# Reworked pipeline of the paired fp16 input projections: earlier scales and sums, packed weight halves, and result rows rotated between odd and even conv pairs

A Trainium2 kernel in Tile, reviewed for correctness before it was run.

## The reference

~~~python
import jax, jax.numpy as jnp
from jax import lax
import numpy as np
D_MODEL = 1024
BATCH = 1
SEQ = 128
DEPTH = 1
DEC_BATCH = 1
DEC_SEQ = 512
PAST_LEN = 128
GRID_W = 64
N_HEADS = 16
N_KV_HEADS = 4
HEAD_DIM = 64
ATT_WIDTH = N_HEADS * HEAD_DIM
KV_WIDTH = N_KV_HEADS * HEAD_DIM
CONV_WIDTH = D_MODEL
CONV_K = 3
D_FF = 2816
Q_BLOCK = 128
ROPE_THETA = 10000.0
AXIS_DIM = HEAD_DIM // 2
N_ADA = 6
EPS = 1e-6
IN_SPLITS = (ATT_WIDTH, KV_WIDTH, KV_WIDTH, CONV_WIDTH, CONV_WIDTH, CONV_WIDTH, D_MODEL, D_MODEL)
IN_WIDTH = 3 * CONV_WIDTH + ATT_WIDTH + 2 * KV_WIDTH + 2 * D_MODEL
kernel_name = "hybrid_diffusion_prefix_gqa_shortconv_step"
def rms_norm(x, g):
    xf = x.astype(jnp.float32)
    y = xf * lax.rsqrt(jnp.mean(xf * xf, axis=-1, keepdims=True) + EPS)
    return (y * g.astype(jnp.float32)).astype(x.dtype)
def dwconv3(x, w):
    xp = jnp.pad(x, ((0, 0), (1, 1), (0, 0)))
    return w[0] * xp[:, :-2] + w[1] * xp[:, 1:-1] + w[2] * xp[:, 2:]
def axial_rope_tables(n):
    rows = n // GRID_W
    row = jnp.repeat(jnp.arange(rows, dtype=jnp.float32), GRID_W)
    col = jnp.tile(jnp.arange(GRID_W, dtype=jnp.float32), rows)
    inv = jnp.power(ROPE_THETA, -jnp.arange(0, AXIS_DIM, 2, dtype=jnp.float32) / AXIS_DIM)
    ang_r = row[:, None] * inv[None, :]
    ang_c = col[:, None] * inv[None, :]
    return (jnp.cos(ang_r), jnp.sin(ang_r), jnp.cos(ang_c), jnp.sin(ang_c))
def _rotate(xh, cos, sin):
    half = xh.shape[-1] // 2
    x1, x2 = xh[..., :half], xh[..., half:]
    c = cos[None, :, None, :]
    s = sin[None, :, None, :]
    return jnp.concatenate([x1 * c - x2 * s, x1 * s + x2 * c], axis=-1)
def apply_axial_rope(x, tabs):
    cr, sr, cc, sc = tabs
    xf = x.astype(jnp.float32)
    out = jnp.concatenate([_rotate(xf[..., :AXIS_DIM], cr, sr), _rotate(xf[..., AXIS_DIM:], cc, sc)], axis=-1)
    return out.astype(x.dtype)
def block_attention(q, k, v):
    B, N, H, D = q.shape
    KV = k.shape[2]
    G = H // KV
    qb_len = Q_BLOCK if N % Q_BLOCK == 0 else N
    nb = N // qb_len
    scale = D ** -0.5
    qb = q.reshape(B, nb, qb_len, KV, G, D).transpose(1, 0, 2, 3, 4, 5)
    def one_block(qblk):
        s = jnp.einsum('bqkgd,btkd->bkgqt', qblk, k).astype(jnp.float32) * scale
        p = jax.nn.softmax(s, axis=-1).astype(v.dtype)
        return jnp.einsum('bkgqt,btkd->bqkgd', p, v)
    o = lax.map(one_block, qb)
    return o.transpose(1, 0, 2, 3, 4, 5).reshape(B, N, H * D)
def mixer(u, p, rope_tabs, ctx_k, ctx_v):
    B, N, _ = u.shape
    z = u @ p["w_in"]
    idx = np.cumsum(np.array(IN_SPLITS))[:-1].tolist()
    q, k, v, b_gate, c_gate, x_in, g_att, g_conv = jnp.split(z, idx, axis=-1)
    q = rms_norm(q.reshape(B, N, N_HEADS, HEAD_DIM), p["q_norm"])
    k = rms_norm(k.reshape(B, N, N_KV_HEADS, HEAD_DIM), p["k_norm"])
    v = v.reshape(B, N, N_KV_HEADS, HEAD_DIM)
    if rope_tabs is None:
        q_used, keys, vals = q, k, v
    else:
        q_used = apply_axial_rope(q, rope_tabs)
        keys = jnp.concatenate([ctx_k.astype(k.dtype), apply_axial_rope(k, rope_tabs)], axis=1)
        vals = jnp.concatenate([ctx_v.astype(v.dtype), v], axis=1)
    att = block_attention(q_used, keys, vals) @ p["w_att_out"]
    conv = (b_gate * dwconv3(c_gate * x_in, p["conv_w"])) @ p["w_conv_out"]
    merged = jax.nn.sigmoid(g_att) * att + jax.nn.sigmoid(g_conv) * conv
    return merged @ p["w_o"], k, v
def conv_ffn(u, p):
    up = dwconv3(u @ p["w_up"], p["conv_ffn"])
    g, val = jnp.split(up, 2, axis=-1)
    return (jax.nn.silu(g) * val) @ p["w_down"]
def trunk_layer(h, ada, p, rope_tabs, ctx_k, ctx_v):
    sh1, sc1, g1, sh2, sc2, g2 = jnp.split(ada, N_ADA, axis=-1)
    u = rms_norm(h, p["g_pre1"]) * (1 + sc1) + sh1
    mo, k, v = mixer(u, p, rope_tabs, ctx_k, ctx_v)
    h = h + g1 * rms_norm(mo, p["g_post1"])
    u = rms_norm(h, p["g_pre2"]) * (1 + sc2) + sh2
    h = h + g2 * rms_norm(conv_ffn(u, p), p["g_post2"])
    return h, k, v
def setup_inputs(seed: int = 0) -> dict:
    key = jax.random.key(seed)
    ks = jax.random.split(key, 24)
    f32 = jnp.float32
    nrm = lambda k, shape, s: (jax.random.normal(k, shape, f32) * s)
    gain = lambda k, shape: 1.0 + 0.05 * jax.random.normal(k, shape, f32)
    return {
        "x_prompt": nrm(ks[0], (BATCH, SEQ, D_MODEL), 1.0),
        "x_sample": nrm(ks[1], (DEC_BATCH, DEC_SEQ, D_MODEL), 1.0),
        "cache_k": nrm(ks[2], (DEC_BATCH, DEPTH, PAST_LEN, N_KV_HEADS, HEAD_DIM), 1.0),
        "cache_v": nrm(ks[3], (DEC_BATCH, DEPTH, PAST_LEN, N_KV_HEADS, HEAD_DIM), 1.0),
        "c": nrm(ks[4], (DEC_BATCH, D_MODEL), 1.0),
        "c_ctx": nrm(ks[5], (D_MODEL,), 1.0),
        "w_ada": nrm(ks[6], (DEPTH, D_MODEL, N_ADA * D_MODEL), 0.5 * D_MODEL ** -0.5),
        "b_ada": nrm(ks[7], (DEPTH, N_ADA * D_MODEL), 0.01),
        "g_pre1": gain(ks[8], (DEPTH, D_MODEL)),
        "g_post1": gain(ks[9], (DEPTH, D_MODEL)),
        "g_pre2": gain(ks[10], (DEPTH, D_MODEL)),
        "g_post2": gain(ks[11], (DEPTH, D_MODEL)),
        "w_in": nrm(ks[12], (DEPTH, D_MODEL, IN_WIDTH), D_MODEL ** -0.5),
        "q_norm": gain(ks[13], (DEPTH, HEAD_DIM)),
        "k_norm": gain(ks[14], (DEPTH, HEAD_DIM)),
        "w_att_out": nrm(ks[15], (DEPTH, ATT_WIDTH, D_MODEL), ATT_WIDTH ** -0.5),
        "conv_w": nrm(ks[16], (DEPTH, CONV_K, CONV_WIDTH), CONV_K ** -0.5),
        "w_conv_out": nrm(ks[17], (DEPTH, CONV_WIDTH, D_MODEL), CONV_WIDTH ** -0.5),
        "w_o": nrm(ks[18], (DEPTH, D_MODEL, D_MODEL), D_MODEL ** -0.5),
        "w_up": nrm(ks[19], (DEPTH, D_MODEL, 2 * D_FF), D_MODEL ** -0.5),
        "conv_ffn": nrm(ks[20], (DEPTH, CONV_K, 2 * D_FF), CONV_K ** -0.5),
        "w_down": nrm(ks[21], (DEPTH, D_FF, D_MODEL), D_FF ** -0.5),
    }
def reference(x_prompt, x_sample, cache_k, cache_v, c, c_ctx, w_ada, b_ada, g_pre1, g_post1, g_pre2, g_post2,
              w_in, q_norm, k_norm, w_att_out, conv_w, w_conv_out, w_o, w_up, conv_ffn, w_down):
    rope_tabs = axial_rope_tables(x_sample.shape[1])
    h_p = x_prompt
    h_s = x_sample
    new_ks = []
    new_vs = []
    for i in range(DEPTH):
        p = {
            "g_pre1": g_pre1[i], "g_post1": g_post1[i], "g_pre2": g_pre2[i], "g_post2": g_post2[i],
            "w_in": w_in[i], "q_norm": q_norm[i], "k_norm": k_norm[i], "w_att_out": w_att_out[i],
            "conv_w": conv_w[i], "w_conv_out": w_conv_out[i], "w_o": w_o[i],
            "w_up": w_up[i], "conv_ffn": conv_ffn[i], "w_down": w_down[i],
        }
        ada_ctx = (jax.nn.silu(c_ctx) @ w_ada[i] + b_ada[i])[None, None, :]
        ada_lat = (jax.nn.silu(c) @ w_ada[i] + b_ada[i])[:, None, :]
        h_p, k_ctx, v_ctx = trunk_layer(h_p, ada_ctx, p, None, None, None)
        new_ks.append(k_ctx)
        new_vs.append(v_ctx)
        h_s, _, _ = trunk_layer(h_s, ada_lat, p, rope_tabs, cache_k[:, i], cache_v[:, i])
    new_k = jnp.stack(new_ks, axis=1)
    new_v = jnp.stack(new_vs, axis=1)
    return (h_p, h_s, new_k, new_v)
_drawn_inputs = setup_inputs
def setup_inputs(seed=0):
    import zlib
    import numpy as np
    out = dict(_drawn_inputs(seed))
    spreads = {}
    factors = {'cache_k': 8.0,
     'cache_v': 8.0,
     'b_ada': 3.529,
     'g_post1': 3.463,
     'g_pre2': 2.903,
     'g_post2': 3.943,
     'q_norm': 8.0}
    for name, (base, spread) in spreads.items():
        noise = np.random.default_rng([zlib.crc32(name.encode()), seed]).standard_normal(out[name].shape)
        drawn = base * np.exp(spread * noise) if base else spread * noise
        out[name] = __import__('jax').numpy.asarray(drawn.astype(out[name].dtype))
    for name, factor in factors.items():
        out[name] = (out[name] * factor).astype(out[name].dtype)
    return out
~~~

## The kernel before

This version passed the check below.

Parts that the change does not touch are left out, as marked.

~~~python
import math
import re
from contextlib import ExitStack
import numpy as np
import concourse.bass as bass
import concourse.tile as tile
from concourse import mybir
from concourse.masks import make_identity
from concourse._compat import with_exitstack
F32 = mybir.dt.float32
F32R = mybir.dt.float32r
F16 = mybir.dt.float16
BF16 = mybir.dt.bfloat16
I32 = mybir.dt.int32
AF = mybir.ActivationFunctionType
ALU = mybir.AluOpType
AX = mybir.AxisListType
D = 1024
KT = 8
NCTX = 128
NTOK = 640
NT = 5
HD = 64
NH = 16
NKV = 4
DFF = 2816
NJ = DFF // 128
HALF = NTOK // 2
NCOL = 644
NACT = NCOL - 2
PARTS = (((0, 128, 1), (128, 320, 130)), ((0, 320, 322),))
NRING = 4
FLAG = 3
DLAG = 4
EPS = 1e-6
O_K, O_V, O_B, O_C, O_X, O_GA, O_GC = 1024, 1280, 1536, 2560, 3584, 4608, 5632
OFF = 192
BLKS = ((0, 320), (320, 640))
ZB = 4
XB = 4
WARM = 32
SEGS = ((0, NCTX), (NCTX, NTOK))
PLAN = """
# ... lines 44 to 84 left out
POOL_WAY = "11111111111111111111111101111100"
# ... lines 86 to 101 left out
def trunk_layer(ctx, tc, x_prompt, x_sample, cache_k, cache_v, c, c_ctx, w_ada, b_ada, g_pre1, g_post1, g_pre2,
# ... lines 103 to 105 left out
    V, S, G, PE = nc.vector, nc.scalar, nc.gpsimd, nc.tensor
# ... lines 107 to 115 left out
    const = ctx.enter_context(tc.tile_pool(name="const", bufs=1))
    wp = ctx.enter_context(tc.tile_pool(name="wp", bufs=3))
    ra = ctx.enter_context(tc.tile_pool(name="ra", bufs=1))
    dp = ctx.enter_context(tc.tile_pool(name="dp", bufs=1, space=bass.MemoryType.DRAM))
    early = ExitStack()
    ps = early.enter_context(tc.tile_pool(name="ps", bufs=1, space=bass.MemoryType.PSUM))
    single = ExitStack()
    psa = single.enter_context(tc.tile_pool(name="psa", bufs=1, side="right", space=bass.MemoryType.PSUM))
    turn = [0, 0]
    cnt = [0]
    def nm(s):
        cnt[0] += 1
        return f"{s}_{cnt[0]}"
    def region(pool, tag, shape, dtype, name):
        return pool.tile([128] + shape, dtype, tag=tag, name=name)
# ... lines 131 to 140 left out
    def ps2():
        turn[0] += 1
        return ps.tile([128, 1024], F32, tag=f"s2{turn[0] % 3}", name=nm("s2"), bufs=1)
    def ps1():
        turn[1] += 1
        return psa.tile([128, 512], F32, tag=f"s1{turn[1] % 2}", name=nm("s1"), bufs=1)
# ... lines 147 to 151 left out
    def raw_tile():
        return wp.tile([128, 1024], F32, tag="raw", name=nm("raw"), bufs=3)
# ... lines 154 to 159 left out
    def split(raw):
        n = raw.shape[1]
        hi = wp.tile([128, 1024], F32R, tag="whi", name=nm("whi"), bufs=3)
        lo = wp.tile([128, 1024], F32R, tag="wlo", name=nm("wlo"), bufs=3)
# ... lines 164 to 205 left out
    ident = const.tile([128, 128], F32, name="ident")
    make_identity(nc, ident)
    sel = const.tile([128, 32], F32, name="sel")
    V.reduce_sum(sel, ident.rearrange("p (j c) -> p c j", c=32), axis=AX.X)
    sel2 = const.tile([128, 4], F32, name="sel2")
    V.reduce_sum(sel2.rearrange("p (a c) -> p a c", a=2), ident.rearrange("p (a h c) -> p a c h", a=2, h=2)[:, :, 0:2, :], axis=AX.X)
    mhalf = const.tile([128, 8], F32, name="mhalf")
    G.memset(mhalf, -0.5)
    s32 = const.tile([128, 32 * KT + 30], F32, name="s32")
    G.memset(s32, 0.0)
    svec = s32[:, 0:32 * KT].rearrange("p (k c) -> p k c", c=32)
    feat = const.tile([128, 104], F32, name="feat")
    F_B, F_PRE1, F_PRE2, F_CONV = 16, 64, 72, 80
    scsh = const.tile([128, KT, 4], F32, name="scsh")
    mod = const.tile([128, 2, 2, KT], F32, name="mod")
    ones = const.tile([128, 32], F32, name="ones")
    G.memset(ones, 1.0)
    bct = dp.tile([32, 128], F32, name="bct")
    sht = dp.tile([12, 128], F32, name="sht")
    hd = dp.tile([NT, 128, D], F32, name="hd")
    actd = dp.tile([NJ, 128, NACT], F32, name="actd")
    actl = dp.tile([NJ, 128, NACT], F32, name="actl")
    UH = region(ra, "r0", [KT, NTOK], F32R, "UH")
    UL = region(ra, "r1", [KT, NTOK], F32R, "UL")
    def rstd_of(ssq, n, inv, pool):
        var = pool.tile([128, n], F32, tag=f"var{n}", name=nm("var"), bufs=NT)
        r = pool.tile([128, n], F32, tag=f"rstd{n}", name=nm("rstd"), bufs=NT)
# ... lines 233 to 292 left out
    gp = gates.enter_context(tc.tile_pool(name="gp", bufs=1, side="right"))
    gate0 = gp.tile([128, NTOK], F32, name="gate0")
    atts = ExitStack()
    kvp_ = atts.enter_context(tc.tile_pool(name="kv", bufs=1))
    fixed = ctx.enter_context(ExitStack())
    fixed.enter_context(tc.manual_schedule(engines={mybir.EngineType.PE, mybir.EngineType.Activation, mybir.EngineType.DVE}))
    with tc.tile_pool(name="pro", bufs=2) as pro, tc.manual_schedule(engines={mybir.EngineType.SP}):
        warm = pro.tile([128, 1], F32, name="warm", bufs=1)
# ... lines 301 to 304 left out
        def load_rows(srcs, eng):
            rows = pro.tile([72, 128], F32, tag="rows", name=nm("rows"), bufs=2)
# ... lines 307 to 313 left out
        GROUPS = ((0,), (1,), (2, 3), (4, 5), (6,), (7,))
        JOINT = (0, 3, 4, 5)
        araws = {}
        def araw_tile():
            return pro.tile([128, 1024], F32, tag="araw", name=nm("araw"), bufs=4)
# ... lines 319 to 325 left out
        XT = region(ra, "r3", [NT, D], F32, "XT")
# ... lines 327 to 345 left out
        def square(t):
            junk = pro.tile([128, D], F32, tag="junk", name=nm("junk"), bufs=1)
            ssq = pro.tile([128, 1], F32, tag="ssq", name=nm("ssq"), bufs=NT)
            S.activation(junk, XT[:, t, :], AF.Square, accum_out=ssq)
            rs[t] = rstd_of(ssq, 1, 1.0 / D, pro)
        def normal(t):
            xns[t] = pro.tile([128, D], F32, tag="xn", name=nm("xn"), bufs=XB)
# ... lines 353 to 388 left out
        def ada1_copy(g, a=0, b=2):
            if a == 0:
                es[g] = pro.tile([128, 256], F32, tag="e", name=nm("e"))
# ... lines 392 to 414 left out
        def modulate(f, a=0, b=NTOK, between=()):
            if a == 0:
                us[f] = pro.tile([128, NTOK], F32, tag="u", name=nm("u"))
# ... lines 418 to 436 left out
        KH = kvp_.tile([128, NKV, NTOK], F32R, name="KH")
        KL = kvp_.tile([128, NKV, NTOK], F32R, name="KL")
        KCH = kvp_.tile([128, NKV, 128], F32R, name="KCH")
        KCL = kvp_.tile([128, NKV, 128], F32R, name="KCL")
        VV = kvp_.tile([128, 6, 256], F32, name="VV")
# ... lines 442 to 482 left out
        whi, wlo = (wp.tile([128, 1024], F32R, tag=x, name=nm(x), bufs=3)[:, 0:512] for x in ("whi", "wlo"))
# ... lines 484 to 522 left out
        for f in range(2, KT):
# ... lines 524 to 528 left out
            if f == 2:
# ... lines 530 to 540 left out
                both = [kvp_.tile([128, 9, HD], F32, name=x) for x in ("tabq", "tabk")]
# ... lines 542 to 576 left out
    AH = Halves(NTOK, F32R, "AH")
    AL = region(ra, "r3", [KT, NTOK], F32R, "AL")
# ... lines 579 to 589 left out
    SHIFT = 15
    works = []
    def work(name, eng, do, after=(), rooms=()):
        works.append(Work(name, eng, do, list(after), list(rooms)))
        return works[-1]
    def also(w, eng, do):
        w.ways.append((eng, do))
        return w
# ... lines 598 to 619 left out
    with tc.tile_pool(name="att", bufs=1) as at:
        def slots(tag, n, shape, dtype=F32):
            return [at.tile([128] + shape, dtype, name=f"{tag}{i}") for i in range(n)]
        def any_of(tag, n):
            return [((tag, i),) for i in range(n)]
        NE, NP_, NT_, NZ, NX, NF, NQ = 2, 5, 6, 3, 3, 3, 4
        ES, PS, PT = slots("E", NE, [NTOK]), slots("P", NP_, [2 * NTOK], F16), slots("PT", NT_, [10, 128], F16)
        ZS, XS, FS, QS = slots("Z", NZ, [260]), slots("X", NX, [256]), slots("QF", NF, [256]), slots("QT", NQ, [2, 2, 128], F32R)
        rq = at.tile([128, NKV * NT, 4], F32, name="rq")
        rk = at.tile([128, NT, 4], F32, name="rk")
        ssqs = at.tile([128, 4, 4], F32, name="ssqs")
        marks = at.tile([128, 8, 12], F32, name="marks")
        vrow = at.tile([128, 256], F32, name="vrow")
        vcol = at.tile([128, 8], F32, name="vcol")
        backs = at.tile([128, 2], F32, name="backs")
        some = at.tile([128, 128], BF16, name="some")
# ... lines 636 to 638 left out
        warm = at.tile([128, 1], F32, name="warm")
        for z in ZS:
            V.memset(z.rearrange("p (h d) -> p h d", h=4)[:, :, HD:HD + 1], EPS)
        VH = VV.rearrange("p s c -> p (s c)").bitcast(F16).rearrange("p (w s c) -> p w s c", w=2, s=6)
        held = {}
        def area(i):
            if i not in held:
                held[i] = ps.tile([128, 1024], F32, tag=f"s2{i}", name=nm("s2"), bufs=1)
            return held[i]
        def bank_of(i):
            if i < 6:
                return area(i // 2)[:, i % 2 * 512:i % 2 * 512 + 512]
            if i not in held:
                held[i] = psa.tile([128, 512], F32, tag=f"s1{i - 6}", name=nm("s1"), bufs=1)
# ... lines 653 to 655 left out
        AREAS = [(("B", 2 * i), ("B", 2 * i + 1)) for i in range(3)]
        ANY = [(("B", 6),), (("B", 7),)] + AREAS
# ... lines 658 to 674 left out
        def cut(u, pos, early=True):
            made = {}
            old = users_of.get(u - 3, [])
            def hi():
                raw = state["raw"][u]
                made["x"] = (raw,) + tuple(wp.tile([128, 1024], F32R, tag=x, name=nm(x), bufs=3) for x in ("whi", "wlo"))
# ... lines 681 to 816 left out
        LOADS = [("u", u) for u in range(10, 20)]
# ... lines 818 to 855 left out
        HOST = 2
# ... lines 857 to 864 left out
        for n, (g, t, pi) in enumerate(steps):
# ... lines 866 to 953 left out
            def pv(g=g, t=t, pi=pi, pvr=pvr, trs=trs, vc_=vc_, mk=mk):
                p = at_bank(pvr)
                for i in range(2) if t == 0 else (pi,):
                    for h in range(2):
                        c = 8 + 2 * i + h if t == 0 else 8 + h
                        PE.matmul(p[64 * h:64 * h + 64, 256 + 128 * i:384 + 128 * i], mk[:, c:c + 1].broadcast_to((128, 64)), ident,
                                  start=True, stop=True, tile_position=(0, 64 * h), skip_group_check=True)
                ks = ((0, 5),) if t == 0 else tuple((k, k) for k in range(5))
                for i in range(2) if t == 0 else (pi,):
                    for k, s in ks:
                        for m, (w, part) in enumerate(((0, 0), (0, 1), (1, 0))):
                            for h in range(2):
                                src = slot(PT, trs[0])[:, 4 * part + 2 * i + h, :] if t == 0 else slot(PT, trs[h])[:, 5 * part + k, :]
                                PE.matmul(p[64 * h:64 * h + 64, i * 128:i * 128 + 128], VH[:, w, s, vc_], src, start=k == 0 and m == 0,
                                          stop=k == ks[-1][0] and m == 2, tile_position=(0, 64 * h), skip_group_check=True)
            pvs.append(work(f"pv{n}", "PE", pv, [x[0] for x in pts[n]] + invs + v_ready, [pvr] + trs))
            if pi in (None, 1):
# ... lines 971 to 993 left out
        for blk in range(3):
            pz = Room(banks(6, 7))
            c0, c1 = 256 * blk, min(256 * blk + 256, NTOK)
            for c in range(4):
                def gate(c=c, c0=c0, c1=c1, pz=pz):
                    p = at_bank(pz, c1 - c0)
                    for k in (2 * c, 2 * c + 1):
                        mm3_loose(p, *state["cut"][16].at(k), UH[:, k, c0:c1], UL[:, k, c0:c1], k == 0, k == KT - 1)
                glast = work(f"gate0 {blk}.{c}", "PE", gate, cut_lo[16] + [glast], [pz])
                users_of.setdefault(16, []).append(glast)
            work(f"gate0 out {blk}", "ACT", lambda c0=c0, c1=c1, pz=pz: S.activation(gate0[:, c0:c1], at_bank(pz, c1 - c0), AF.Copy),
                 [glast], [pz])
        g1 = Room(AREAS)
        scored = [w for w in works if w.name == f"s{len(steps) - 1}"]
        for blk, (b0, b1) in enumerate(BLKS):
            for c in range(4):
                def gate(c=c, b0=b0, b1=b1):
                    for k in (2 * c, 2 * c + 1):
                        mm3_loose(area_of(g1)[:, OFF + b0:OFF + b1], *state["cut"][17].at(k), UH[:, k, b0:b1], UL[:, k, b0:b1], k == 0, k == KT - 1)
                glast = work(f"gate1 {blk}.{c}", "PE", gate, cut_lo[17] + [glast] + scored, [g1])
                users_of.setdefault(17, []).append(glast)
# ... lines 1015 to 1022 left out
    rb = ctx.enter_context(tc.tile_pool(name="rb", bufs=1))
    MA = region(rb, "r4", [KT, NTOK], F32, "MA")
    S.activation(MA[:, KT - 2, :], gate0, AF.Sigmoid)
    gates.close()
    sm_ = ctx.enter_context(tc.tile_pool(name="sm", bufs=2))
    S.activation(MA[:, KT - 1, :], gate1[:, OFF:OFF + NTOK], AF.Sigmoid)
    single.close()
    pools = [ctx.enter_context(tc.tile_pool(name="pa", bufs=1, side="right", space=bass.MemoryType.PSUM))]
    def bank(i):
        if i >= 2 and len(pools) == 1:
            early.close()
            pools.append(ctx.enter_context(tc.tile_pool(name="pb", bufs=1, space=bass.MemoryType.PSUM)))
        return pools[i >= 2].tile([128, 512], F32, tag=f"b{i}", name=nm(f"b{i}"))
    cut, raws, pair, TT = {}, {}, {}, {}
    def hi_of(key, raw, to=None):
        n = raw.shape[1]
        if to is None:
            to = tuple(wp.tile([128, 1024], F32R, tag=x, name=nm(x), bufs=3)[:, :n] for x in ("whi", "wlo"))
        cut[key] = (raw, *to)
        S.activation(to[0], raw, AF.Copy)
    def lo_of(key):
        raw, hi, lo = cut[key]
        V.tensor_tensor(out=lo, in0=raw, in1=hi.bitcast(F32), op=ALU.subtract)
    def block(out, key, half, right, start, stop):
# ... lines 1047 to 1049 left out
        for k in range(4):
            ws = slice(k * 128, (k + 1) * 128)
            for n, (p, q) in enumerate(((wh, th), (wh, tl), (wl, th))):
                PE.matmul(out, p[:, ws], q[:, k, :], start=start and k == 0 and n == 0, stop=stop and k == 3 and n == 2,
                          skip_group_check=True)
    def temp(tag):
        return sm_.tile([128, HALF], F32, tag=tag, name=nm(tag), bufs=1)
    def copied(j, tag, b, n=HALF):
        t = pair[j, tag] = temp(tag)[:, 0:n]
        S.activation(t, pair[j][b], AF.Copy)
    def added(dst, j, tag, b):
        V.tensor_tensor(out=dst, in0=pair[j][b], in1=pair.pop((j, tag)), op=ALU.add)
    def minus(out, a, b):
# ... lines 1063 to 1065 left out
    RIGHT = {"A11": "B11", "A12": "B21", "S2": "T2", "S1": "T1", "S3": "T3", "S4": "B22", "A22": "T4"}
    PLACE = {"A11": (0, 0), "A12": (0, 1), "S1": (1, 0), "S2": (1, 1), "S3": (2, 0), "S4": (2, 1), "A22": (3, 0)}
    HT = NTOK // 2
    WA = rb.tile([128, 4 * NTOK], F32, tag="r7a", name="WA")
    WB = rb.tile([128, 3328], F32, tag="r7b", name="WB")
    MS = WB[:, 2 * NTOK:2 * NTOK + 2048]
    ROWS = [WA[:, i * NTOK:(i + 1) * NTOK] for i in range(4)] + [WB[:, i * NTOK:(i + 1) * NTOK] for i in range(4)]
    for i in range(2):
        for h in range(2):
            TT[f"wB{i + 1}{h + 1}"] = tuple(x[:, 4 * i:4 * i + 4, h * HT:(h + 1) * HT] for x in (UH, UL))
    SHARED = {"r5a": ("T1", "T2"), "r5b": ("T3", "T4"), "r6a": ("B11", "B21"), "r6b": ("B22",)}
    fp16s = {}
    scal = sm_.tile([128, 4 * 24], F32, name="scal", bufs=1)
    C1, C1INV, SSQ, MINUS = (scal[:, 90 + i:91 + i] for i in range(4))
    G.memset(MINUS, -1.0)
    MAGIC = float(0x5f3759df + (14 << 23))
    def total_of(p, sums):
        for i, a in enumerate(sums):
            PE.matmul(p[:, 400:402], a.broadcast_to((128, 128)), ones[:, 0:2], start=i == 0, stop=i == len(sums) - 1, skip_group_check=True)
    def scale_of(out, p):
        V.tensor_scalar(out=out.bitcast(I32), in0=p[:, 400:401].bitcast(I32), scalar1=-0.5, scalar2=MAGIC, op0=ALU.mult, op1=ALU.add)
    def quad(x, i):
        return x[:, i * 4 * HT:(i + 1) * 4 * HT].rearrange("p (k c) -> p k c", k=4)
    Xa, Xb, Xc, Xd = quad(WA, 0), quad(WA, 1), quad(WB, 0), quad(WB, 1)
    def whole(out, name):
        hi, lo = TT["w" + name]
        V.tensor_tensor(out=out, in0=hi.bitcast(F32), in1=lo.bitcast(F32), op=ALU.add)
    def right_of(name, x):
        tag = next(t for t, names in SHARED.items() if name in names)
        i = SHARED[tag].index(name)
        if tag not in fp16s:
            fp16s[tag] = rb.tile([128, 2, 2, 4 * HT], F16, tag=tag, name=f"M{tag}")
        z = fp16s[tag][:, i].rearrange("p i (k c) -> p i k c", k=4)
        hi, lo = TT["m" + name] = (z[:, 0], z[:, 1])
        S.activation(hi, x, AF.Copy, scale=C1)
        V.scalar_tensor_tensor(out=lo, in0=x, scalar=C1, in1=hi, op0=ALU.mult, op1=ALU.subtract)
    making = [
# ... lines 1103 to 1107 left out
    def plain_gemm(n, hi, lo, xh, xl):
        outs = []
        for h, (b0, b1) in enumerate(BLKS):
            outs.append(bank((2 * n + h) % 8)[:, 0:HT])
            for k in range(KT):
                ws = slice(k * 128, (k + 1) * 128)
                mm3(outs[h], hi[:, ws], lo[:, ws], xh.at(k)[:, b0:b1], xl[:, k, b0:b1], k == 0, k == KT - 1)
        return outs
    PAIRS = [("GA", i) for i in range(1, 4)] + [(x, i) for i in range(4) for x in "CXB"] + [("GC", i) for i in range(4)]
    NP = len(PAIRS)
    AT = {"GA": O_GA, "C": O_C, "X": O_X, "B": O_B, "GC": O_GC}
    ROWS_OF = {"C": 0, "X": 1, "B": 2}
    def mrows(m):
        x, i = PAIRS[m]
        r = ROWS_OF[x] if x in ROWS_OF else (i - 1 if x == "GA" else i)
        return ROWS[2 * r], ROWS[2 * r + 1]
    def col_load(key, w, c0):
        raw = raws[key] = raw_tile()
        nc.sync.dma_start(raw.rearrange("p (k c) -> p k c", c=128), w[:, c0:c0 + 128].rearrange("(k p) c -> p k c", p=128))
    rawp = {}
    def mload(m):
        if not rawp:
            rawp["r0"], rawp["r1"] = (region(ra, f"r{i}", [5, 1024], F32, f"RAWM{i}") for i in range(2))
        x, i = PAIRS[m]
        for h in range(2):
            raws["m", m, h] = both_raw(m)[:, h, :]
            o = AT[x] + (2 * i + h) * 128
            nc.sync.dma_start(raws["m", m, h].rearrange("p (k c) -> p k c", c=128), w_in[:, o:o + 128].rearrange("(k p) c -> p k c", p=128))
    def both_raw(m):
        i = m % 3
        return rawp[("r0", "r0", "r1")[i]][:, (0, 2, 0)[i]:(0, 2, 0)[i] + 2, :]
    def vload(n):
        col_load(("v", n), w_conv_out, n * 128)
    def msquare(m):
        junk = fp16s["r6b"][:, 1].rearrange("p i c -> p (i c)").bitcast(BF16)[:, 0:2048]
        S.activation(junk, both_raw(m).rearrange("p i c -> p (i c)"), AF.Square, accum_out=SSQ)
    def dscale(m):
        return scal[:, m:m + 1]
    def unscale(m, sign=1):
        return scal[:, 24 + m:25 + m] if sign > 0 else scal[:, 48 + m:49 + m]
    def mscale(m, p):
        scale_of(dscale(m), p)
        x = PAIRS[m][0]
        G.tensor_scalar(out=unscale(m), in0=dscale(m), scalar1=C1, scalar2=None, op0=ALU.mult)
        G.tensor_tensor(out=unscale(m), in0=unscale(m), in1=MINUS, op=ALU.pow)
        if x in "XB":
            G.tensor_tensor(out=unscale(m), in0=unscale(m), in1=unscale(m - 1), op=ALU.mult)
        if x not in "CX":
            G.tensor_tensor(out=unscale(m, -1), in0=unscale(m), in1=MINUS, op=ALU.mult)
    def msums(m):
        a1, a2 = raws["m", m, 0], raws["m", m, 1]
        s1, s2, s3, s4 = (MS[:, i * 512:(i + 1) * 512] for i in range(4))
# ... lines 1160 to 1165 left out
    def mhi(m, part):
        src = {0: raws["m", m, 0], 1: MS[:, 0:1024], 2: MS[:, 1024:2048], 3: raws["m", m, 1][:, 512:1024]}[part]
        n = src.shape[1]
        to = tuple(wp.tile([128, 1024], F16, tag=x, name=nm(x), bufs=3)[:, :n] for x in ("whi", "wlo"))
        cut["m", m, part] = (src, *to)
        S.activation(to[0], src, AF.Copy, scale=dscale(m))
    def mlo(m, part):
        raw, hi, lo = cut["m", m, part]
        V.scalar_tensor_tensor(out=lo, in0=raw, scalar=dscale(m), in1=hi, op0=ALU.mult, op1=ALU.subtract)
    def vcut(j):
        hi_of(("v", j), raws["v", j])
        lo_of(("v", j))
    def mix(m, extra):
        d0, d1 = mrows(m)
        nxt = m + 1 if m + 1 < NP else None
        full = [bank((3 * m + i) % 8) for i in range(3)]
        pair["m", m] = tuple(x[:, 0:HT] for x in full)
        def step(x):
            b = 1 if x == "A12" else 2 if x in ("S1", "S4") else 0
            part, half = PLACE[x]
            block(pair["m", m][b], ("m", m, part), half, "m" + RIGHT[x], x in ("A11", "A12", "S1"), True)
        def more(i):
            for f in extra.get(i, ()):
                f()
        if m:
            mix_last(m - 1)
        mlo(m, 1)
        more(0)
        step("A11")
        copied(("m", m), "p1", 0, HT)
        more(1)
        step("A12")
        mhi(m, 2)
        added(d0[:, 0:HT], ("m", m), "p1", 1)
        mlo(m, 2)
        if nxt:
            msquare(nxt)
        more(2)
        step("S2")
        copied(("m", m), "u2", 0, HT)
        more(3)
        step("S1")
        if nxt:
            total_of(full[1], [SSQ])
        copied(("m", m), "p5", 2, HT)
        mhi(m, 3)
        adds = msums(nxt) if nxt else None
        if nxt:
            adds[0]()
        more(4)
        step("S3")
        if nxt:
            mscale(nxt, full[1])
        added(d1[:, HT:], ("m", m), "p5", 0)
        mlo(m, 3)
        if m + 3 < NP:
            mload(m + 3)
        if m + 2 >= NP:
            vload(2 * (m + 2 - NP))
        if nxt:
            mhi(nxt, 0)
            mlo(nxt, 0)
            adds[1]()
        else:
            vcut(0)
        more(5)
        step("S4")
        if nxt:
            mhi(nxt, 1)
        added(d0[:, HT:], ("m", m), "u2", 2)
        if nxt:
            adds[2]()
        if m + 2 >= NP:
            vload(2 * (m + 2 - NP) + 1)
        more(6)
        step("A22")
    def mix_last(m):
        S.activation(mrows(m)[1][:, 0:HT], pair["m", m][0], AF.Copy)
    def times(out, a, b, sign=1.0):
        if isinstance(sign, float) and sign == 1.0:
            V.tensor_tensor(out=out, in0=a, in1=b, op=ALU.mult)
        else:
            V.scalar_tensor_tensor(out=out, in0=a, scalar=sign, in1=b, op0=ALU.mult, op1=ALU.mult)
    acc = WB[:, 3200:3328]
    lent_ada = rb.tile([128, 2, 1024], F32, tag="r6b", name="ada")
    for i in range(2):
        ada2_load(KT + i, lent_ada[:, i])
    for j in range(KT):
# ... lines 1254 to 1257 left out
        if j == 0:
            for i, x in enumerate((scsh[:, :, 0:2], scsh[:, :, 2:4])):
                S.activation(scal[:, 72 + 16 * 0:88].rearrange("p (k c) -> p k c", c=2), x, AF.Square, scale=(8.0 * 2 ** 2.5, 2 ** 0.5)[i],
                             accum_out=(SSQ, C1INV)[i])
        elif j == 1:
            p = bank(4)
            total_of(p, [SSQ, C1INV])
            scale_of(C1, p)
        elif j == 4:
            for m in range(3):
                mload(m)
        elif j == 6:
            msquare(0)
        elif j == 7:
            p = bank(0)
            total_of(p, [SSQ])
            adds = msums(0)
            adds[0]()
            mscale(0, p)
            mhi(0, 0)
            mlo(0, 0)
            adds[1]()
            mhi(0, 1)
            adds[2]()
        outs = plain_gemm(j, *unit.parts, AH, AL)
        for out, (b0, b1) in zip(outs, BLKS):
            if j < 2:
                times(MA[:, j, b0:b1], out, MA[:, KT - 2 + j, b0:b1])
            else:
                S.activation(MA[:, j, b0:b1], out, AF.Copy)
        if j == 1:
            V.tensor_copy(acc, ada2_mm((KT, KT + 1), bank((2 * j + 4) % 8)))
        elif j == 2:
            shift_fold(acc, bank((2 * j + 4) % 8))
    BH = Halves(NTOK, F32R, "BH")
    BL = region(ra, "r3", [KT, NTOK], F32R, "BL")
    def taps_of(i):
        return [feat[:, F_CONV + d * KT + i:F_CONV + d * KT + i + 1] for d in range(3)]
    def conv_tap(y, p, i, d):
        w = taps_of(i)[d]
        for a, b in SEGS:
            o, r = ((a + 1, b), (a, b - 1))[:: 1 if d == 0 else -1]
            V.scalar_tensor_tensor(out=y[:, o[0]:o[1]], in0=p[:, r[0]:r[1]], scalar=w, in1=y[:, o[0]:o[1]], op0=ALU.mult, op1=ALU.add)
    def sigma(x, m, sign=1):
        S.activation(x, x, AF.Sigmoid, scale=unscale(m, sign))
    def b_hi(i, x):
        S.activation(BH.at(i), x, AF.Copy)
    def b_lo(i, x):
        minus(BL[:, i, :], x, BH.at(i).bitcast(F32))
    XG = rawp["r1"].rearrange("p i c -> p (i c)")[:, 2048:4608]
    xaccs, xraw = [[XG[:, i * 768:i * 768 + 768]] for i in range(2)], XG[:, 1536:2304]
    SHIFTS = {(0, 4): 0, (1, 1): 1, (2, 1): 2, (15, 4): 3, (16, 1): 4, (16, 4): 5, (17, 1): 6, (17, 4): 7}
    def shift_add(k):
        for row in range(2):
            gate_add(xaccs, xraw, k, row)
        if k + 1 < KT:
            gate_load(xraw, 3, k + 1, 256)
    def shift_rows():
# ... lines 1316 to 1318 left out
        for h in range(2):
            for row in range(2):
                j, r0 = 64 * h + 32 * row, 6 * row + 3 * h
                nc.sync.dma_start(sht[r0:r0 + 3, :].rearrange("(o f) c -> o (f c)", o=1), out[j:j + 1, :])
        shr = sm_.tile([12, 128], F32, name="shr", bufs=1)
        nc.sync.dma_start(shr, sht)
# ... lines 1325 to 1331 left out
    for m, (x, i) in enumerate(PAIRS):
        ex = {}
        if m == NP - 1:
            shr = shift_rows()
        def also(slot, f, *args):
            ex.setdefault(slot, []).append(lambda: f(*args))
        before = PAIRS[m - 1] if m else (None, None)
        e, o = 2 * before[1] if m else 0, 2 * before[1] + 1 if m else 0
        if before[0] in ("GA", "GC"):
            r0, r1 = mrows(m - 1)
            also(1, sigma, r0, m - 1)
            also(1, sigma, r1, m - 1, -1)
            if before[0] == "GA":
                also(2, times, MA[:, e, :], MA[:, e, :], r0)
                also(2, times, MA[:, o, :], MA[:, o, :], r1)
        elif before[0] == "X":
            c0, c1, y0, y1 = ROWS[:4]
            also(1, times, c0, c0, y0)
            also(1, times, c1, c1, y1)
            also(1, lambda: S.activation(y0, c0, AF.Copy, scale=taps_of(e)[1]))
            also(1, lambda: S.activation(y1, c1, AF.Copy, scale=taps_of(o)[1]))
            also(1, conv_tap, y0, c0, e, 0)
            also(1, conv_tap, y0, c0, e, 2)
            also(3, conv_tap, y1, c1, o, 0)
        elif before[0] == "B":
            c0, c1, y0, y1, b0, b1 = ROWS[:6]
            also(0, conv_tap, y1, c1, o, 2)
            also(1, times, y0, b0, y0, unscale(m - 1))
            also(1, b_hi, e, y0)
            also(1, times, y1, b1, y1, unscale(m - 1, -1))
            also(2, b_hi, o, y1)
            also(2, b_lo, e, y0)
            also(3, b_lo, o, y1)
        for slot in (1, 4):
            if (m, slot) in SHIFTS:
                also(slot, shift_add, SHIFTS[m, slot])
        mix(m, ex)
    MH = [region(rb, f"r5{x}", [4, NTOK], F32R, f"MH{x}") for x in "ab"]
    ML = [region(rb, f"r6{x}", [4, NTOK], F32R, f"ML{x}") for x in "ab"]
    units += [(w_o, 2 * q, 2, 0, 512) for q in range(4)]
    mix_last(NP - 1)
    sigma(ROWS[6], NP - 1)
    sigma(ROWS[7], NP - 1, -1)
    GA0, GA1 = (region(ra, f"r{i}", [5, D], F32, f"GA{i}") for i in range(2))
    gaccs, gvec = [[GA0[:, i, :]] for i in range(2)], GA0[:, 4, :].rearrange("p (i c) -> p i c", i=2)
# ... lines 1377 to 1382 left out
    def scale_columns(p, rows):
        for c in range(4):
            PE.transpose(p[:, c * 128:(c + 1) * 128], rows[:, c * 128:(c + 1) * 128], ident)
        to, b = mod[:, 0].rearrange("p r (h c) -> p r h c", h=2), F_B + 4 * KT
        for f, op, x in ((b, ALU.add, p.rearrange("p (c h r x) -> p r h c x", h=2, r=2, x=32)[:, :, :, :, 0]), (F_PRE2, ALU.mult, to)):
            for row in range(2):
                V.tensor_tensor(out=to[:, row], in0=x[:, row], in1=feat[:, f:f + KT].rearrange("p (h c) -> p h c", h=2), op=op)
    loads = ctx.enter_context(ExitStack())
    loads.enter_context(tc.manual_schedule(engines={mybir.EngineType.SP}))
    for j in range(KT):
        if j + 1 < KT:
            vcut(j + 1)
        else:
            cut_upto(state["next"] + 1)
        if 0 < j < KT - 3:
            vload(j + 3)
        elif j:
            fetch(state["next"] + min(j - 4, 2))
        if j == 0:
# ... lines 1402 to 1410 left out
        if j == 1:
            shift_columns(shr, bank(2))
        sg = ROWS[j]
        for h, (out, (b0, b1)) in enumerate(zip(outs, BLKS)):
            times(sg[:, b0:b1], out, sg[:, b0:b1])
            if h == 0 and j:
                gate_add(gaccs, graws[j], j, 0)
        V.tensor_tensor(out=sg, in0=sg, in1=MA[:, j, :], op=ALU.add)
        for row in range(0 if j == 0 else 1, 2):
            gate_add(gaccs, graws[j], j, row)
# ... lines 1421 to 1426 left out
    WR = region(ra, "r3", [5, D], F32, "WR")
    TX = region(rb, "r4", [5, D], F32, "TX")
    r7 = [rb.tile([128, n], F32, tag=f"r7{x}", name=f"UF{x}") for n, x in ((4 * NTOK, "a"), (3328, "b"))]
    UFS = [x[:, 0:4 * NTOK].rearrange("p (k c) -> p k c", c=NTOK) for x in r7]
    rows3 = r7[1][:, 4 * NTOK:4 * NTOK + 256].rearrange("p (i c) -> p i c", i=2)
    for i, x in (("T1", "a"), ("T3", "b")):
        z = ra.tile([128, 2, 4, HALF], F32R, tag=f"r2{x}", name=f"ZB{i}")
        TT[i] = (z[:, 0], z[:, 1])
    def more_right(names, tag):
        z = ra.tile([128, 4, 4, HALF], F32R, tag=tag, name=f"ZB{tag}")
        for a, i in enumerate(names):
            TT[i] = (z[:, 2 * a], z[:, 2 * a + 1])
    QUAD = {f"{i + 1}{j + 1}": UFS[i][:, :, j * HALF:(j + 1) * HALF] for i in range(2) for j in range(2)}
    def late_right(name, tag):
        z = rb.tile([128, 2, 4, HALF], F32R, tag=tag, name=f"Z{name}")
        TT[name] = (z[:, 0], z[:, 1])
    def lent(name):
        return tuple(x.rearrange("p k c -> p (k c)")[:, :1024] for x in TT[name])
    def right_hi(name, src, a=0, b=HALF):
        S.activation(TT[name][0][:, :, a:b], QUAD[src][:, :, a:b], AF.Copy)
    def right_lo(name, src, a=0, b=HALF):
        V.tensor_tensor(out=TT[name][1][:, :, a:b], in0=QUAD[src][:, :, a:b], in1=TT[name][0][:, :, a:b].bitcast(F32), op=ALU.subtract)
    def bload(dst, which, row):
        r0 = (which * 2 + row) * KT
        nc.sync.dma_start(dst.rearrange("p (f c) -> p f c", c=128),
                          bct[r0:r0 + KT, :].unsqueeze(0).broadcast_to((128, KT, 128)))
    cffn = sm_.tile([128, 132], F32, name="cffn", bufs=1)
    cuts = ((0, 0, 88), (1, 88, 132))
# ... lines 1455 to 1466 left out
    def sq_a(t):
        ssq[t] = sm_.tile([128, 3], F32, tag="ssq", name=nm("ssq"), bufs=NT)
# ... lines 1469 to 1473 left out
    def root(t, ssum, add):
        r = roots[t] = sm_.tile([128, 1], F32, tag="root", name=nm("root"))
# ... lines 1476 to 1499 left out
    def modulated(t, hf):
        row = 1 if t == 0 else 0
        for k in range(4):
# ... lines 1503 to 1505 left out
            if k < 3 - hf:
                S.activation(dst, src, AF.Identity, scale=sc, bias=sh)
            else:
                V.tensor_scalar(out=dst, in0=src, scalar1=sc, scalar2=sh, op0=ALU.mult, op1=ALU.add)
    NPLAIN = 2
    PLAIN_BANKS = {(0, 0, 0): 7, (0, 0, 1): 0, (1, 0, 0): 1, (1, 0, 1): 2, (0, 1, 0): 5, (0, 1, 1): 3, (1, 1, 0): 6, (1, 1, 1): 4}
    RING = (7, 0, 1)
    DBANKS = (2, 3, 4, 5, 6)
    BANKS = {j: tuple(RING[(2 * (j - NPLAIN) + i) % 3] for i in range(2)) for j in range(NPLAIN, NJ)}
# ... lines 1515 to 1542 left out
    def sums(j):
        if "s" not in room:
            room["s"] = rb.tile([128, 5, 512], F32, tag="r5b", name="SUM")
        s, r = room["s"], raws[j].rearrange("p i c -> p (i c)")
        a21, a11, a12 = r[:, 0:512], r[:, 1024:1536], r[:, 1536:2048]
        return (lambda: V.tensor_tensor(out=s[:, 0:3:2, :], in0=a21.unsqueeze(1).broadcast_to((128, 2, 512)),
                                        in1=r[:, 512:1536].rearrange("p (i c) -> p i c", i=2), op=ALU.add),
                lambda: V.tensor_tensor(out=s[:, 1, :], in0=s[:, 0, :], in1=a11, op=ALU.add),
                lambda: V.tensor_tensor(out=s[:, 3, :], in0=s[:, 1, :], in1=a12, op=ALU.add))
    def left(j, part):
        r = raws[j].rearrange("p i c -> p (i c)")
        if part in (0, 3):
# ... lines 1555 to 1560 left out
    def acts(j):
        if "y" not in room:
            room["y"] = region(rb, "r7a", [4, NCOL], F32, "Y")
            room["act"] = [rb.tile([128, NRING, NACT], F32R, tag=f"r6{x}", name=f"ACT{x}") for x in "ab"]
# ... lines 1565 to 1596 left out
    def down_hi(q):
        if "wd" not in room:
            room["wd"] = rb.tile([128, 2, 1024], F32R, tag="r7b", name="WD")
# ... lines 1600 to 1726 left out
    def half_load(q):
        raw = raws["o", q] = raw_tile()
        nc.sync.dma_start(raw.rearrange("p (k c) -> p k c", c=512), w_o[q * 256:(q + 1) * 256, 512:1024].rearrange("(k p) c -> p k c", p=128))
    def half_cut(q, to=None):
        hi_of(("o", q), raws["o", q], to)
        lo_of(("o", q))
# ... lines 1733 to 1779 left out
    KORDER = (0, 1, 2, 3, 6, 7, 4, 5)
# ... lines 1781 to 1908 left out
    AL, AH = [A0[:, i, :] for i in range(3)], [A0[:, 3, :], A1[:, 0, :], A1[:, 1, :]]
    T2 = A1.rearrange("p i c -> p (i c)")[:, 4 * NACT:4 * NACT + 2048]
    A2 = ra.tile([128, 2, 2 * NACT], F32, tag="r2a", name="A2")
    AR = [A2[:, i, :] for i in range(2)]
    EX = region(rb, "r4", [NT, D], F32, "EX")
    GJ = rb.tile([128, 2560], F32, tag="r5a", name="GJ")
    G2, JK = GJ[:, 0:2048].rearrange("p (r c) -> p r c", r=2), GJ[:, 2048:2560]
    RAWS = rb.tile([128, 2560], F32, tag="r5b", name="RAWS")
    SR, TR, C22 = RAWS[:, 0:1024], RAWS[:, 1024:2048], RAWS[:, 2048:2560]
    SS, TS = {}, {2: T2}
    ssqs = sm_.tile([128, NT, 2], F32, name="ssqs", bufs=1)
    def s_room(p):
        i = p % 3
        if i not in SS:
            SS[i] = (ra, rb, rb)[i].tile([128, 2048], F32R, tag=("r2b", "r6a", "r6b")[i], name=f"SS{i}")
        return SS[i]
    def t_room(p):
        i = p % 3
        if i not in TS:
            TS[i] = rb.tile([128, 2048], F32R, tag=("r7a", "r7b")[i], name=f"TS{i}")
# ... lines 1929 to 1934 left out
    def al_load(p):
        if p < NPAIR:
            nc.sync.dma_start(AL[p % 3].bitcast(F32).rearrange("p (k c) -> p k c", k=2), pair_of(actl, p))
    def parted(to, raw):
        S.activation(to[:, 0:1024], raw, AF.Copy)
    def rest_of(to, raw):
        V.tensor_tensor(out=to[:, 1024:2048], in0=raw, in1=to[:, 0:1024].bitcast(F32), op=ALU.subtract)
    X1, X2 = 1 + NCTX, 1 + NCTX + 256
    def prepared(p):
# ... lines 1944 to 1946 left out
        if fresh:
            whi, wlo = (wp.tile([128, 1024], F32R, tag=x, name=nm(x), bufs=3) for x in ("whi", "wlo"))
# ... lines 1949 to 1979 left out
    accs = {}
    def part(p, n):
        u, x, y = state["cut"][base + p], s_room(p), t_room(p)
        l, r = {1: lambda: (share(p, NACT + X1), u.at(1, 0, 256)), 2: lambda: (share(p, X1), u.at(0, 0, 256)),
# ... lines 1984 to 2108 left out
    HELD = 3
# ... lines 2110 to 2155 left out
_INS = ['x_prompt', 'x_sample', 'cache_k', 'cache_v', 'c', 'c_ctx', 'w_ada', 'b_ada', 'g_pre1', 'g_post1', 'g_pre2', 'g_post2',
        'w_in', 'q_norm', 'k_norm', 'w_att_out', 'conv_w', 'w_conv_out', 'w_o', 'w_up', 'conv_ffn', 'w_down']
_OUTS = [((1, 128, 1024), 'float32'), ((1, 512, 1024), 'float32'), ((1, 1, 128, 4, 64), 'float32'), ((1, 1, 128, 4, 64), 'float32')]
def kernel(**inputs):
# ... lines 2160 to 2169 left out
    for name, a in arrays.items():
        args.append(nc.dram_tensor(name, a.shape, _mybir.dt.from_np(a.dtype), kind="ExternalInput").ap())
    for i, (shape, dtype) in enumerate(_OUTS):
        dt = _mybir.dt.from_np(_np.dtype(dtype))
        args.append(nc.dram_tensor(f"out_{i}_dram", shape, dt, kind="ExternalOutput").ap())
# ... lines 2175 to 2179 left out
~~~

## The change

The change spreads the work around each seven-product block multiplication so that the tensor engine waits less for weight cuts and epilogues. Squares are taken two pairs ahead, the scale and block sums of the next pair are made earlier, and two fp16 weight parts share one 4 KiB slot. Odd conv pairs get their own rows for C and X, so the gate product, the taps and the multiplication by B can trail by two, three and four pairs. The shift accumulation moves to steps with less work.

~~~diff
--- before.py
+++ after.py
@@ -1119,13 +1119,17 @@
     ROWS_OF = {"C": 0, "X": 1, "B": 2}
     def mrows(m):
         x, i = PAIRS[m]
         r = ROWS_OF[x] if x in ROWS_OF else (i - 1 if x == "GA" else i)
+        if x == "C" and i % 2:
+            r = 3
+        elif x == "X" and i % 2:
+            return tuple(rawp[t].rearrange("p i c -> p (i c)")[:, o:o + NTOK] for t, o in (("r0", 4096), ("r1", 4352)))
         return ROWS[2 * r], ROWS[2 * r + 1]
     def col_load(key, w, c0):
         raw = raws[key] = raw_tile()
         nc.sync.dma_start(raw.rearrange("p (k c) -> p k c", c=128), w[:, c0:c0 + 128].rearrange("(k p) c -> p k c", p=128))
-    rawp = {}
+    rawp, parts16 = {}, {}
     def mload(m):
         if not rawp:
             rawp["r0"], rawp["r1"] = (region(ra, f"r{i}", [5, 1024], F32, f"RAWM{i}") for i in range(2))
         x, i = PAIRS[m]
@@ -1165,9 +1169,11 @@
         return both, lambda: add(s2, s1, a1[:, 0:512]), lambda: add(s4, s2, a1[:, 512:1024])
     def mhi(m, part):
         src = {0: raws["m", m, 0], 1: MS[:, 0:1024], 2: MS[:, 1024:2048], 3: raws["m", m, 1][:, 512:1024]}[part]
         n = src.shape[1]
-        to = tuple(wp.tile([128, 1024], F16, tag=x, name=nm(x), bufs=3)[:, :n] for x in ("whi", "wlo"))
+        if part % 2 == 0:
+            parts16[m, part // 2] = [wp.tile([128, 2, 1024], F16, tag=x, name=nm(x), bufs=3) for x in ("whi", "wlo")]
+        to = tuple(x[:, part % 2, :n] for x in parts16[m, part // 2])
         cut["m", m, part] = (src, *to)
         S.activation(to[0], src, AF.Copy, scale=dscale(m))
     def mlo(m, part):
         raw, hi, lo = cut["m", m, part]
@@ -1188,54 +1194,52 @@
             for f in extra.get(i, ()):
                 f()
         if m:
             mix_last(m - 1)
+        if nxt:
+            total_of(full[1], [SSQ])
+        mhi(m, 2)
         mlo(m, 1)
+        if nxt:
+            mscale(nxt, full[1])
+        mlo(m, 2)
         more(0)
         step("A11")
         copied(("m", m), "p1", 0, HT)
+        if m + 2 < NP:
+            msquare(m + 2)
         more(1)
         step("A12")
-        mhi(m, 2)
         added(d0[:, 0:HT], ("m", m), "p1", 1)
-        mlo(m, 2)
-        if nxt:
-            msquare(nxt)
+        adds = msums(nxt) if nxt else [lambda: None] * 3
+        adds[0]()
+        adds[1]()
         more(2)
         step("S2")
         copied(("m", m), "u2", 0, HT)
+        mhi(m, 3)
+        adds[2]()
+        mlo(m, 3)
         more(3)
         step("S1")
+        copied(("m", m), "p5", 2, HT)
         if nxt:
-            total_of(full[1], [SSQ])
-        copied(("m", m), "p5", 2, HT)
-        mhi(m, 3)
-        adds = msums(nxt) if nxt else None
-        if nxt:
-            adds[0]()
+            mhi(nxt, 0)
+            mhi(nxt, 1)
         more(4)
         step("S3")
+        added(d1[:, HT:], ("m", m), "p5", 0)
         if nxt:
-            mscale(nxt, full[1])
-        added(d1[:, HT:], ("m", m), "p5", 0)
-        mlo(m, 3)
+            mlo(nxt, 0)
+        else:
+            vcut(0)
         if m + 3 < NP:
             mload(m + 3)
         if m + 2 >= NP:
             vload(2 * (m + 2 - NP))
-        if nxt:
-            mhi(nxt, 0)
-            mlo(nxt, 0)
-            adds[1]()
-        else:
-            vcut(0)
         more(5)
         step("S4")
-        if nxt:
-            mhi(nxt, 1)
         added(d0[:, HT:], ("m", m), "u2", 2)
-        if nxt:
-            adds[2]()
         if m + 2 >= NP:
             vload(2 * (m + 2 - NP) + 1)
         more(6)
         step("A22")
@@ -1278,8 +1282,9 @@
             mlo(0, 0)
             adds[1]()
             mhi(0, 1)
             adds[2]()
+            msquare(1)
         outs = plain_gemm(j, *unit.parts, AH, AL)
         for out, (b0, b1) in zip(outs, BLKS):
             if j < 2:
                 times(MA[:, j, b0:b1], out, MA[:, KT - 2 + j, b0:b1])
@@ -1305,9 +1310,9 @@
     def b_lo(i, x):
         minus(BL[:, i, :], x, BH.at(i).bitcast(F32))
     XG = rawp["r1"].rearrange("p i c -> p (i c)")[:, 2048:4608]
     xaccs, xraw = [[XG[:, i * 768:i * 768 + 768]] for i in range(2)], XG[:, 1536:2304]
-    SHIFTS = {(0, 4): 0, (1, 1): 1, (2, 1): 2, (15, 4): 3, (16, 1): 4, (16, 4): 5, (17, 1): 6, (17, 4): 7}
+    SHIFTS = {(0, 4): 0, (1, 4): 1, (2, 4): 2, (3, 4): 3, (4, 1): 4, (4, 4): 5, (17, 1): 6, (17, 4): 7}
     def shift_add(k):
         for row in range(2):
             gate_add(xaccs, xraw, k, row)
         if k + 1 < KT:
@@ -1335,34 +1340,38 @@
             shr = shift_rows()
         def also(slot, f, *args):
             ex.setdefault(slot, []).append(lambda: f(*args))
         before = PAIRS[m - 1] if m else (None, None)
-        e, o = 2 * before[1] if m else 0, 2 * before[1] + 1 if m else 0
         if before[0] in ("GA", "GC"):
+            e, o = 2 * before[1], 2 * before[1] + 1
             r0, r1 = mrows(m - 1)
-            also(1, sigma, r0, m - 1)
-            also(1, sigma, r1, m - 1, -1)
+            also(5, sigma, r0, m - 1)
+            also(5, sigma, r1, m - 1, -1)
             if before[0] == "GA":
-                also(2, times, MA[:, e, :], MA[:, e, :], r0)
-                also(2, times, MA[:, o, :], MA[:, o, :], r1)
-        elif before[0] == "X":
-            c0, c1, y0, y1 = ROWS[:4]
-            also(1, times, c0, c0, y0)
-            also(1, times, c1, c1, y1)
-            also(1, lambda: S.activation(y0, c0, AF.Copy, scale=taps_of(e)[1]))
-            also(1, lambda: S.activation(y1, c1, AF.Copy, scale=taps_of(o)[1]))
-            also(1, conv_tap, y0, c0, e, 0)
-            also(1, conv_tap, y0, c0, e, 2)
-            also(3, conv_tap, y1, c1, o, 0)
-        elif before[0] == "B":
-            c0, c1, y0, y1, b0, b1 = ROWS[:6]
-            also(0, conv_tap, y1, c1, o, 2)
-            also(1, times, y0, b0, y0, unscale(m - 1))
-            also(1, b_hi, e, y0)
-            also(1, times, y1, b1, y1, unscale(m - 1, -1))
-            also(2, b_hi, o, y1)
-            also(2, b_lo, e, y0)
-            also(3, b_lo, o, y1)
+                also(6, times, MA[:, e, :], MA[:, e, :], r0)
+                also(6, times, MA[:, o, :], MA[:, o, :], r1)
+        for back, n in ((2, "C"), (3, "C"), (4, "C")):
+            if m >= back and PAIRS[m - back][0] == n:
+                i0 = PAIRS[m - back][1]
+                e, o = 2 * i0, 2 * i0 + 1
+                (c0, c1), (y0, y1), (b0, b1) = (mrows(m - back + a) for a in range(3))
+                if back == 2:
+                    also(4, times, c0, c0, y0)
+                    also(4, times, c1, c1, y1)
+                    also(5, lambda y=y0, c=c0, w=taps_of(e)[1]: S.activation(y, c, AF.Copy, scale=w))
+                    also(5, lambda y=y1, c=c1, w=taps_of(o)[1]: S.activation(y, c, AF.Copy, scale=w))
+                    also(6, conv_tap, y0, c0, e, 0)
+                elif back == 3:
+                    also(4, conv_tap, y0, c0, e, 2)
+                    also(6, conv_tap, y1, c1, o, 0)
+                    also(6, conv_tap, y1, c1, o, 2)
+                else:
+                    also(4, times, y0, b0, y0, unscale(m - 2))
+                    also(4, times, y1, b1, y1, unscale(m - 2, -1))
+                    also(5, b_hi, e, y0)
+                    also(5, b_hi, o, y1)
+                    also(6, b_lo, e, y0)
+                    also(6, b_lo, o, y1)
         for slot in (1, 4):
             if (m, slot) in SHIFTS:
                 also(slot, shift_add, SHIFTS[m, slot])
         mix(m, ex)
~~~

## The check

The check is the build for the chip, then a run in the instruction-level simulator with its race detector on. The run must end, and the outputs must be finite and agree with the reference within bounds. The ways it can end:

A. it passes
B. a data race: two accesses to the same memory (SBUF, PSUM or DRAM) that nothing orders, a PSUM bank conflict among them
C. a semaphore race: a wait that different increments can meet, or an increment or clear that is not ordered with a wait and can change what the wait sees
D. deadlock or hang: instructions wait on each other for ever, whether the build finds the cycle, the simulator stops, or the run times out
E. NaN or inf turns up in an output or on the way
F. wrong values: finite, but they differ from the reference by more than the check allows
G. a read of memory that was never written or still holds another tile's data, or an access out of bounds
H. the build refuses the kernel: no space, an operand or instruction that the hardware rules do not allow, or a check of the builder such as low-precision accumulation
I. the chip stops the program with an error

## The review, before the run

**Result rows against the block sums (least trusted).** `MS = WB[:, 2 * NTOK:2 * NTOK + 2048]` covers WB columns 1280 to 3328. `ROWS[6]` is WB 1280:1920 and `ROWS[7]` is WB 1920:2560, so both lie inside `MS`. Before the change only GC3 (m=18) used them, when no later pair needed sums. Now `if x == "C" and i % 2: r = 3` sends C1 (m=6) and C3 (m=12) there.

Trace of `mix(6)`, with s1=1280:1792, s2=1792:2304, s3=2304:2816, s4=2816:3328:
- After A12, `added(d0[:, 0:HT], ...)` writes 1280:1600. `adds[0]()` for pair 7 then writes s1 and s3, so the first half of C1 is lost.
- `mhi(7, 1)` reads s1 and s2 while they are still correct.
- After S3, `added(d1[:, HT:], ...)` writes 2240:2560, over the end of s2 and the first 256 columns of s3.
- After S4, `added(d0[:, HT:], ...)` writes 1600:1920, over s1 and s2. `mix_last(6)` then writes 1920:2240.
- `mix(7)` runs `mhi(m, 2)` on 2304:3328 and `mlo(m, 1)` on 1280:2304. Both now read C1 results as weight sums.

Everything is inside one tile, so Tile orders these overlaps in program order. The result is corrupted data, not a race.

**Size of the damage.** A pair has 262144 weights of variance 1/1024, so the sum of squares is about 256. `MAGIC` gives 2^14/sqrt(256), so `dscale` is about 1024. The modulation scales give a C1 constant of about 7.7. An unscaled C result is therefore about 7.7 × 1024 × z, near 8000. `S.activation(to[0], src, AF.Copy, scale=dscale(m))` multiplies it by 1024 again, to about 8e6, into F16 whose limit is 65504. Nearly every clobbered element overflows to inf. The low part subtracts that inf, and S3 and S4 of pair 7 then mix infinities of both signs into NaN. X1, its conv channels and both hidden outputs follow. If the cast saturated, the values would be finite and badly wrong.

**Checked and found safe**
- X odd rows: r0 4096:4736 lies past `both_raw`, which ends at 4096. r1 4352:4992 lies past `xraw`, which ends at 2048+2304=4352.
- `SSQ`: `msquare(m + 2)` comes after `total_of` for m+1 and before the next total. `msquare(1)` at j=7 follows `total_of` for pair 0.
- Raw buffers: `mload(m + 3)` reuses the buffer of m after `mlo(m, 3)`. `msquare(m + 2)` reads a load issued one mix earlier, or at j=4 for the first ones.
- Sums without the alias: `mlo(m, 1)` and `mlo(m, 2)` come before `adds[0]()` of the next pair, so one MS buffer is enough.
- Weight slots: `[128, 2, 1024]` F16 is 4096 bytes, as before. Each pair takes two slots of three. (m+1,1) reuses (m,0), last read by S1 of m. (m+1,0) reuses (m-1,1), last read by A22 of m-1. No wait points forward.
- PSUM: `total_of(full[1], ...)` comes before A12, and `mscale` reads column 400. A12 opens its own group in that bank and must wait for that read. `full[0]` and `full[2]` are untouched.
- Bank reuse: 3m+i mod 8 returns to banks of m-3 and m-2, already drained.
- Delayed epilogue: C0 ends at mix 6, before C2 at 9. The X0 rows end at mix 7, before X2 at 10. The B rows are read in slot 4 of mix 7, before B1 at 8. `unscale(m - 2)` at back 4 is the B pair.
- `sigma` of GA and GC and `times` of GA trail by one mix, and their rows are not rewritten before then.
- Shapes, the keyword lambdas and the empty `adds` of the last pair are consistent.

Chances: A 4%, B 2%, C 1%, D 3%, E 69%, F 17%, G 2%, H 2%, I 0%.
Forecast: E

## The result

The version produced NaN or inf.

~~~text
NonfiniteError: whi_242_5253 has 32557 nonfinite elements, 24.839019775390625%
~~~

## The repair

A later version passed the same check. Against the failing version:

~~~diff
--- before.py
+++ after.py
@@ -1115,26 +1115,28 @@
         return outs
     PAIRS = [("GA", i) for i in range(1, 4)] + [(x, i) for i in range(4) for x in "CXB"] + [("GC", i) for i in range(4)]
     NP = len(PAIRS)
     AT = {"GA": O_GA, "C": O_C, "X": O_X, "B": O_B, "GC": O_GC}
     ROWS_OF = {"C": 0, "X": 1, "B": 2}
     def mrows(m):
         x, i = PAIRS[m]
         r = ROWS_OF[x] if x in ROWS_OF else (i - 1 if x == "GA" else i)
         if x == "C" and i % 2:
-            r = 3
+            while len(odd_rows) < 2:
+                odd_rows.append(raw_tile()[:, 0:NTOK])
+            return tuple(odd_rows)
         elif x == "X" and i % 2:
             return tuple(rawp[t].rearrange("p i c -> p (i c)")[:, o:o + NTOK] for t, o in (("r0", 4096), ("r1", 4352)))
         return ROWS[2 * r], ROWS[2 * r + 1]
     def col_load(key, w, c0):
         raw = raws[key] = raw_tile()
         nc.sync.dma_start(raw.rearrange("p (k c) -> p k c", c=128), w[:, c0:c0 + 128].rearrange("(k p) c -> p k c", p=128))
-    rawp, parts16 = {}, {}
+    rawp, parts16, odd_rows = {}, {}, []
     def mload(m):
         if not rawp:
             rawp["r0"], rawp["r1"] = (region(ra, f"r{i}", [5, 1024], F32, f"RAWM{i}") for i in range(2))
         x, i = PAIRS[m]
         for h in range(2):
             raws["m", m, h] = both_raw(m)[:, h, :]
             o = AT[x] + (2 * i + h) * 128
             nc.sync.dma_start(raws["m", m, h].rearrange("p (k c) -> p k c", c=128), w_in[:, o:o + 128].rearrange("(k p) c -> p k c", p=128))
     def both_raw(m):
~~~

## Which parts matter

Each of these was run through the same check:

- only the part of the repair at lines 1131 to 1131 (from `rawp, parts16 = {}, {}`) of the failing version: produced NaN or inf, as before

## Why

**The fault.** Two sets of live data were given the same columns of tile `WB`. `MS = WB[:, 2 * NTOK:2 * NTOK + 2048]` is WB 1280:3328 and holds the next pair's weight sums. `ROWS` takes `WB[:, i * NTOK:(i + 1) * NTOK]` for its last four entries, so `ROWS[6]` is 1280:1920 and `ROWS[7]` is 1920:2560. Both lie inside `MS`.

Before the change `mrows` returned those rows for the last GC pair alone, and no later pair needs sums then. The new branch `if x == "C" and i % 2: r = 3` makes `mrows` return them for the odd C pairs. Counting `PAIRS` gives three GA pairs and then C, X, B for each `i`. C1 is therefore m=6 and X1 is m=7.

**Order of events.**
- In `mix(6)`, after A12, `adds[0]()` and `adds[1]()` build the sums of pair 7. `adds[2]()` follows after S2.
- `mhi(nxt, 1)` then reads 1280:2304 while those columns still hold sums.
- After S3, `added(d1[:, HT:], ("m", m), "p5", 0)` writes C1 results to 2240:2560.
- In `mix(7)`, `mhi(m, 2)` reads `MS[:, 1024:2048]`, which is 2304:3328. Its first 256 columns, 2304:2560, are now C1 results.

All of this is in one tile, so the accesses are ordered and no race is reported. The data is simply wrong.

**The message.** 32557 elements at 24.839% means 131072 checked elements, or 128 × 1024. A 1024-column `whi` fits part 0, 1 or 2. Part 3 has 512 columns.

The overlap is 256 × 128 = 32768 elements, and the 32557 nonfinite elements are 99.4% of that. `mhi` multiplies by `dscale`, about 1024, into an F16 tile, so any stored value above about 64 in size overflows. If the stored values are roughly normal, 0.64% below 64 implies a spread of about 7900. That agrees with C results that still carry both scales. The same overlap occurs for C3 and X3, but X1 comes first.

**Further damage behind the first stop.**
- `added(d0[:, 0:HT], ...)` writes 1280:1600 just before pair 7's sums. The lines that make the first two sums are left out; the return line shows that s2 and s4 are built from others.
- `mlo(7, 1)` reads 1280:2304 after C1 results have been written there.
- In `mix(7)` the sums of pair 8 fill all of `MS`, before `times` reads C1 in `mix(8)`.

So the overlap harms both sides, and moving one read would not mend it.

**The repair.** The hunk in `mrows` removes the fault. Odd C pairs now get two tiles from `raw_tile()`, made once and kept in `odd_rows`. They share no columns with `MS`, so this is a cure and not a silenced check, and the whole version passed.

The other changed line, `rawp, parts16, odd_rows = {}, {}, []`, only declares the list. Run alone, it produced NaN or inf as before. The `mrows` hunk needs that declaration, so the two belong together. The hunk without it was not run.

The two tiles fit because the shown users of tag `raw` in this phase, the `vload` calls, start at m=17. The last read of C3 is at m=15.

**Not settled.** The suffix of `whi_242_5253` is not counted out here. No run isolates each of the damages listed above.

## On a chip

Yes. The code itself stores results and weight sums at the same SBUF columns in a fixed order, so a chip would also multiply by wrong weights and gate with wrong C rows. Nothing shown says whether its F16 conversion yields inf or saturates; the output would be wrong in either case.

## The review in hindsight

The review was right and chose E. The deciding step was turning both names into column ranges of `WB`: "both lie inside `MS`". It then walked `mix(6)` and `mix(7)` in code order and worked out the overflow. Its "first 256 columns of s3" is the 32768-element window whose size fits the run's 32557 nonfinite elements. Its estimate "near 8000" agrees with the spread that the finite remainder implies.

Three small flaws exist. "so the first half of C1 is lost" is too large for that step: `d0[:, 0:HT]` is half of one of two rows, a quarter of the pair's result. It also left out that the sums of pair 8, made in `mix(7)`, overwrite every C1 column before `mix(8)` reads them. It named S4 of pair 7 beside S3, but by `PLACE` S4 takes the second half of part 2, which is s4 at 2816:3328, and C1 results end at 2560, so the weights of S4 are clean. None of these affects the forecast. The NaN it traced through the products was not needed, since the high cut already held nonfinite values.

## What to carry to other kernels

When a change gives a result a new place among existing views of a shared tile, write every view as a column range and list what else lives there over the new lifetime. Views that overlap inside one SBUF tile are, outside a critical section, ordered by the framework, so neither the build nor the race detector objects. A slot that was safe for the last trip only may hold a working buffer on every earlier trip. In a nonfinite report, divide count by percentage to get the checked size, and compare the count with the computed overlap.
